# A change to a kernel

A Trainium2 kernel in Tile. Each change is traced through the code before it is run; then its result is given, and at the end why.

## The inputs

From the reference program:

~~~python
D_MODEL = 1024
BATCH = 1
SEQ = 256
DEPTH = 1
CHUNK = 64
D_CONV = D_MODEL
CONV_WIDTH = 31
D_SGU = D_MODEL
SGU_BLOCK = 128
SGU_GROUPS = 8
SGU_GROUP_DIM = D_SGU // SGU_GROUPS
D_IN = 2 * D_CONV + 2 * D_SGU + 2 * D_MODEL
SPLITS = (D_CONV, 2 * D_CONV, 2 * D_CONV + 2 * D_SGU, 2 * D_CONV + 2 * D_SGU + D_MODEL)
N_EXPERTS = 32
TOP_K = 4
D_EXPERT = D_MODEL
SWIGLU_LIMIT = 7.0
SWIGLU_ALPHA = 1.702
MOE_BLOCK = 128
LN_EPS = 1e-5
DEEPNORM_ALPHA = float((2 * DEPTH) ** 0.25)
DEEPNORM_BETA = float((8 * DEPTH) ** -0.25)
kernel_name = "hybrid_conv_sgu_moe_deepnorm_adaln"
_drawn_inputs = setup_inputs
def setup_inputs(seed: int = 0) -> dict:
    key = jax.random.key(seed)
    ks = jax.random.split(key, 32)
    L, D = DEPTH, D_MODEL
    return {
        "x": _normal(ks[0], (BATCH, SEQ, D), 1.0),
        "c": _normal(ks[1], (BATCH, D), 1.0),
        "w_mod": _normal(ks[2], (L, D, 6 * D), 0.5 * D ** -0.5),
        "b_mod": _normal(ks[3], (L, 6 * D), 0.02),
        "w_in": _normal(ks[4], (L, D, D_IN), D ** -0.5),
        "b_in": _normal(ks[5], (L, D_IN), 0.02),
        "conv_w": _normal(ks[6], (L, CONV_WIDTH, D_CONV), CONV_WIDTH ** -0.5),
        "conv_b": _normal(ks[7], (L, D_CONV), 0.02),
        "ln_a_g": 1.0 + _normal(ks[8], (L, D_CONV), 0.05),
        "ln_a_b": _normal(ks[9], (L, D_CONV), 0.02),
        "w_a": _normal(ks[10], (L, D_CONV, D), D_CONV ** -0.5),
        "b_a": _normal(ks[11], (L, D), 0.02),
        "ln_v_g": 1.0 + _normal(ks[12], (L, D_SGU), 0.05),
        "ln_v_b": _normal(ks[13], (L, D_SGU), 0.02),
        "w_s": _normal(ks[14], (L, SGU_GROUPS, SGU_BLOCK, SGU_BLOCK), SGU_BLOCK ** -0.5),
        "b_s": 1.0 + _normal(ks[15], (L, SGU_GROUPS, SGU_BLOCK), 0.1),
        "w_b": _normal(ks[16], (L, D_SGU, D), D_SGU ** -0.5),
        "b_b": _normal(ks[17], (L, D), 0.02),
        "w_out": _normal(ks[18], (L, D, D), DEEPNORM_BETA * D ** -0.5),
        "b_out": _normal(ks[19], (L, D), 0.02),
        "post1_g": 1.0 + _normal(ks[20], (L, D), 0.05),
        "post1_b": _normal(ks[21], (L, D), 0.02),
        "w_router": _normal(ks[22], (L, D, N_EXPERTS), D ** -0.5),
        "b_router": _normal(ks[23], (L, N_EXPERTS), 0.01),
        "w_gu": _normal(ks[24], (L, N_EXPERTS, D, 2 * D_EXPERT), D ** -0.5),
        "b_gu": _normal(ks[25], (L, N_EXPERTS, 2 * D_EXPERT), 0.02),
        "w_dn": _normal(ks[26], (L, N_EXPERTS, D_EXPERT, D), DEEPNORM_BETA * D_EXPERT ** -0.5),
        "b_dn": _normal(ks[27], (L, N_EXPERTS, D), 0.02),
        "post2_g": 1.0 + _normal(ks[28], (L, D), 0.05),
        "post2_b": _normal(ks[29], (L, D), 0.02),
    }
def setup_inputs(seed=0):
    import zlib
    import numpy as np
    out = dict(_drawn_inputs(seed))
    spreads = {}
    factors = {'b_mod': 4.417,
     'b_in': 8.0,
     'conv_b': 8.0,
     'ln_a_g': 24.209,
     'ln_a_b': 49.231,
     'b_a': 36.194,
     'ln_v_g': 25.128,
     'ln_v_b': 53.924,
     'b_s': 7.572,
     'b_b': 39.865,
     'b_out': 8.0,
     'b_router': 31.959,
     'b_gu': 26.384,
     'b_dn': 8.0,
     'post2_b': 2.931}
    for name, (base, spread) in spreads.items():
        noise = np.random.default_rng([zlib.crc32(name.encode()), seed]).standard_normal(out[name].shape)
        drawn = base * np.exp(spread * noise) if base else spread * noise
        out[name] = __import__('jax').numpy.asarray(drawn.astype(out[name].dtype))
    for name, factor in factors.items():
        out[name] = (out[name] * factor).astype(out[name].dtype)
    return out
~~~

## The kernel

This version passes the check below. Parts that the changes do not touch are left out, as marked.

~~~python
from contextlib import ExitStack
import concourse.bass as bass
import concourse.tile as tile
from concourse import mybir
from concourse.bass import ds
from concourse.masks import make_identity
from concourse._compat import with_exitstack
F32 = mybir.dt.float32
F32R = mybir.dt.float32r
I32 = mybir.dt.int32
U32 = mybir.dt.uint32
AF = mybir.ActivationFunctionType
ALU = mybir.AluOpType
ET = mybir.EngineType
PSUM = bass.MemoryType.PSUM
P = 128
T = 256
NT = 2
D = 1024
KC = 8
E = 32
TOPK = 4
TAPS = 31
PADL = TAPS - 1
NJOB = 40
NSTATIC = 31
NMAX = 39
LN_EPS = 1e-5
ALPHA = float(2.0 ** 0.25)
SW_A = 1.702
OFF = 1000.0
C_CONVB, C_LNAG, C_LNAB, C_BA, C_BB, C_LNVG, C_LNVB, C_BIN = 31, 32, 33, 34, 35, 36, 37, 38
NPAR = 44
NAT_V = (0, 2, 3)
NAT_U = (0, 2, 3)
NAT_G = (0, 2, 3)
NAT_B = ()
NAT_A = ()
NAT_O = ()
NAT_E = ()
AHEAD = 2
NSPL = 2
N_RAW, N_HI, N_LO = 4, 9, 5
MANUAL = {ET.DVE}
@with_exitstack
def kernel_body(ctx, tc, a, out):
    nc = tc.nc
    pe, ve, sc, gp, sp = nc.tensor, nc.vector, nc.scalar, nc.gpsimd, nc.sync
    const = ctx.enter_context(tc.tile_pool(name="const", bufs=1))
    rawp = ctx.enter_context(tc.tile_pool(name="rawp", bufs=N_RAW))
    hip = ctx.enter_context(tc.tile_pool(name="hip", bufs=N_HI))
    lop = ctx.enter_context(tc.tile_pool(name="lop", bufs=N_LO))
    a8 = ctx.enter_context(tc.tile_pool(name="a8", bufs=8))
    yap = ctx.enter_context(tc.tile_pool(name="yap", bufs=1))
    sm = ctx.enter_context(tc.tile_pool(name="sm", bufs=2))
    big = ctx.enter_context(tc.tile_pool(name="big", bufs=3, space=PSUM))
    msp = ctx.enter_context(tc.tile_pool(name="msp", bufs=2, space=PSUM))
    mix = ctx.enter_context(ExitStack())
    rows = mix.enter_context(tc.tile_pool(name="rows", bufs=5))
    tmp = mix.enter_context(tc.tile_pool(name="tmpm", bufs=2))
    uid = [0]
    def nm(s):
        uid[0] += 1
        return f"{s}_{uid[0]}"
    def A8(shape, dt=F32, name="a8"):
        return a8.tile(shape, dt, name=nm(name), tag="a8")
    def BIG():
        return big.tile([P, D], F32, name=nm("big"), tag="big")
    def MS():
        return msp.tile([P, 512], F32, name=nm("ms"), tag="ms")
    def ROW(name, n=P):
        return rows.tile([n, D], F32, name=nm(name), tag="row")
    def f(t):
        return t.bitcast(F32)
    def split(src, hi, lo):
        sc.copy(hi, src)
        ve.tensor_tensor(lo, src, f(hi), op=ALU.subtract)
    def raw_tile():
        return rawp.tile([P, 2 * D], F32, name=nm("raw"), tag="raw")
    def bc_ap(ap, n):
        return bass.AP(tensor=ap.tensor, offset=ap.offset, ap=[[0, P], [1, n]])
    def bcast_pair(n0, n1, eng):
        t = A8([P, 2, D], name="pair")
        for i, n in enumerate((n0, n1)):
            eng.dma_start(t[:, i], bc_ap(a[n], D))
        return t
    class Chunk:
        def __init__(self, load, native):
            self.load, self.native = load, native
            self.raw = self.hi = self.lo = None
    chunks = []
    issued = [0]
    def chunk(i):
        while issued[0] <= min(i + AHEAD, len(chunks) - 1):
# ... lines 95 to 97 left out
            if not c.native:
                c.hi, c.lo = [], []
                for q in range(NSPL):
                    n = 2 * D // NSPL
                    hi = hip.tile([P, n], F32R, name=nm("hi"), tag="hi")
                    lo = lop.tile([P, n], F32R, name=nm("lo"), tag="lo")
                    split(c.raw[:, q * n:(q + 1) * n], hi, lo)
                    for o in range(0, n, D):
                        c.hi.append(hi[:, o:o + D])
                        c.lo.append(lo[:, o:o + D])
        return chunks[i]
    def load_rows2(w, c0, ci):
        raw = raw_tile()
        sp.dma_start(raw.rearrange("p (k c) -> p k c", k=2),
                     w[ci * 256:(ci + 1) * 256, c0:c0 + D].rearrange("(k p) c -> p k c", p=P))
        return raw
    seq = {}
    def push_block(key, w, c0, native):
        seq[key] = len(chunks)
        for ci in range(4):
            chunks.append(Chunk(lambda ci=ci: load_rows2(w, c0, ci), ci in native))
    for b, nat in ((1, ()), (0, ()), (3, NAT_V), (2, NAT_U), (5, NAT_G), (4, NAT_G)):
        push_block(("in", b), a["w_in"][0], b * D, nat)
    push_block("b", a["w_b"][0], 0, NAT_B)
    push_block("a", a["w_a"][0], 0, NAT_A)
    push_block("out", a["w_out"][0], 0, NAT_O)
    st = [dict() for _ in range(NMAX)]
    def expert_reg(j):
        if "e" not in st[j]:
            st[j]["e"] = sp.value_load(ints[0:1, j:j + 1], min_val=0, max_val=E - 1)
        return st[j]["e"]
    def load_gu(j, k):
        raw = raw_tile()
        if j == 0:
            src = a["w_gu"][0, 0, k * P:(k + 1) * P]
        else:
            src = a["w_gu"][0, ds(expert_reg(j), 1), k * P:(k + 1) * P].rearrange("o p c -> p (o c)")
        sp.dma_start(raw, src)
        return raw
    def load_dn(j, ci):
        raw = raw_tile()
        if j == 0:
            src = a["w_dn"][0, 0, ci * 256:(ci + 1) * 256].rearrange("(k p) c -> p k c", p=P)
        else:
            src = a["w_dn"][0, ds(expert_reg(j), 1), ci * 256:(ci + 1) * 256].rearrange("o (k p) c -> p (o k) c", p=P)
        sp.dma_start(raw.rearrange("p (k c) -> p k c", k=2), src)
        return raw
    def push_gu(j):
        seq["gu", j] = len(chunks)
        for k in range(KC):
            chunks.append(Chunk(lambda k=k: load_gu(j, k), k in NAT_E))
    def push_dn(j):
        seq["dn", j] = len(chunks)
        for ci in range(4):
            chunks.append(Chunk(lambda ci=ci: load_dn(j, ci), False))
    for j in range(NSTATIC):
        push_gu(j)
        if j:
            push_dn(j - 1)
    push_dn(NSTATIC - 1)
    crow = tmp.tile([KC, P], F32, name="crow", tag="m2")
    sp.dma_start(crow, a["c"][0].rearrange("(k p) -> k p", p=P))
    ident = const.tile([P, P], F32, name="ident")
    make_identity(nc, ident)
    ones = const.tile([P, P], F32, name="ones")
    gp.memset(ones, 1.0)
    csil = tmp.tile([KC, P], F32, name="csil", tag="m2")
    sc.activation(csil, crow, AF.Silu)
    condT = const.tile([P, KC], F32, name="condT")
    pc = MS()
    pe.transpose(pc[:, :KC], csil, ident[:KC, :KC])
    ve.tensor_copy(condT, pc[:, :KC])
    def mod_chunk(part, k):
        raw = raw_tile()
        sp.dma_start(raw, a["w_mod"][0, k * P:(k + 1) * P, part * 2048:(part + 1) * 2048])
        return raw
    def mod_acc(part):
        acc = A8([P, 2048], name="macc")
        gp.memset(acc, 0.0)
        gp.dma_start(acc[0:1], a["b_mod"][0:1, part * 2048:(part + 1) * 2048])
        return acc
    def mod_add(acc, raw, k):
        ve.scalar_tensor_tensor(acc, raw, condT[:, k:k + 1], acc, op0=ALU.mult, op1=ALU.add)
# ... lines 181 to 190 left out
    onesD = const.tile([P, P], F32, name="onesD")
    gp.memset(onesD, 1.0 / D)
    jp = tmp.tile([P, P], F32, name="jp", tag="m2")
    gp.iota(jp, pattern=[[1, P]], base=0, channel_multiplier=-1, allow_small_or_imprecise_dtypes=True)
    iota_s = const.tile([P, P], F32, name="iota_s")
    gp.iota(iota_s, pattern=[[1, P]], base=1, channel_multiplier=0, allow_small_or_imprecise_dtypes=True)
    pio = const.tile([P, 1], F32, name="pio")
    gp.iota(pio, pattern=[[0, 1]], base=0, channel_multiplier=1, allow_small_or_imprecise_dtypes=True)
    eps = const.tile([P, 1], F32, name="eps")
    gp.memset(eps, LN_EPS)
    rep = const.tile([E, P], F32, name="rep")
    gp.iota(rep.rearrange("p (q e) -> p q e", q=4), pattern=[[0, 4], [1, E]], base=0, channel_multiplier=-1,
            allow_small_or_imprecise_dtypes=True)
    gp.tensor_scalar(rep, rep, 0.0, None, op0=ALU.is_equal)
    hmask = const.tile([P, 2], F32, name="hmask")
# ... lines 206 to 208 left out
    triu = const.tile([P, P], F32, name="triu")
    gp.tensor_scalar(triu, jp, 0.0, None, op0=ALU.is_ge)
    strict = const.tile([E, E], F32, name="strict")
    gp.tensor_scalar(strict, jp[:E, :E], 0.0, None, op0=ALU.is_gt)
    dshift = const.tile([P, P], F32, name="dshift")
    gp.tensor_tensor(dshift, jp, jp, op=ALU.mult)
    gp.tensor_scalar(dshift, dshift, 4096.0, None, op0=ALU.is_equal)
    pio1 = const.tile([P, 1], F32, name="pio1")
    gp.tensor_scalar(pio1, pio, OFF + 1.0, None, op0=ALU.add)
    hi64 = const.tile([P, 1], F32, name="hi64")
    gp.tensor_scalar(hi64, pio, 64.0, -64.0, op0=ALU.is_ge, op1=ALU.mult)
    e0 = const.tile([E, 1], F32, name="e0")
    gp.tensor_scalar(e0, pio[:E], 0.0, None, op0=ALU.is_equal)
    iota_j = const.tile([E, NJOB], F32, name="iota_j")
    gp.tensor_scalar(iota_j, iota_s[:E, :NJOB], -1.0, None, op0=ALU.add)
    def ln_stats(src):
        bst = sm.tile([P, 2, 6], F32, name=nm("bst"), tag="bst")
        for i in range(2):
            ve.bn_stats(bst[:, i], src[:, i * 512:(i + 1) * 512])
        mv = sm.tile([P, 2], F32, name=nm("mv"), tag="mv")
        ve.bn_aggr(mv, bst)
        rs = sm.tile([P, 1], F32, name=nm("rs"), tag="rs")
        sc.activation(rs, mv[:, 1:2], AF.Sqrt, bias=eps, scale=1.0)
        ve.reciprocal(rs, rs)
        return mv[:, 0:1], rs
    def ln_plain(dst, src):
        mu, rs = ln_stats(src)
        ve.tensor_scalar(dst, src, mu, rs, op0=ALU.subtract, op1=ALU.mult)
    def ln_affine(dst, src, g, b):
        mu, rs = ln_stats(src)
        ve.scalar_tensor_tensor(dst, src, mu, g, op0=ALU.subtract, op1=ALU.mult)
        ve.scalar_tensor_tensor(dst, dst, rs, b, op0=ALU.mult, op1=ALU.add)
    ps0, ps1 = BIG(), BIG()
    outs = [t_[:, n * 512:(n + 1) * 512] for t_ in (ps0, ps1) for n in range(2)]
    for k in range(KC):
        if k:
            raws.append(mod_chunk(0, k))
        if k == 2:
            for t in range(NT):
                ln_plain(xs[:, t], xs[:, t])
        if k in (1, 3, 5):
            mod_add(acc, raws[k], k)
            continue
        if k == KC - 1:
            for n in range(4):
                pe.matmul(outs[n], lhsT=ones, rhs=acc[:, n * 512:(n + 1) * 512], start=False, stop=False)
        for n in (2, 3, 0, 1):
            pe.matmul(outs[n], lhsT=condT[:, k:k + 1].to_broadcast([P, P]), rhs=raws[k][:, n * 512:(n + 1) * 512],
                      start=k == 0, stop=k == KC - 1)
    for t in range(NT):
        ve.scalar_tensor_tensor(xs[:, t], ps1, 1.0, xs[:, t], op0=ALU.add, op1=ALU.mult)
        ve.tensor_tensor(xs[:, t], xs[:, t], ps0, op=ALU.add)
    hT = A8([P, KC, T], name="hT")
    hT_hi = A8([P, KC, T], F32R, "hThi")
    hT_lo = A8([P, KC, T], F32R, "hTlo")
    for kk in range(KC // 2):
        ps = MS()
        for i in range(2):
            k = kk * 2 + i
            for t in range(NT):
                pe.transpose(ps[:, i * T + t * P:i * T + (t + 1) * P], xs[:, t, k * P:(k + 1) * P], ident)
        k2s = slice(kk * 2, kk * 2 + 2)
        sc.copy(hT[:, k2s].rearrange("p k t -> p (k t)"), ps)
        split(hT[:, k2s], hT_hi[:, k2s], hT_lo[:, k2s])
    par = const.tile([P, KC, NPAR], F32, name="par")
    pt = MS()
    for k in range(KC):
        pe.transpose(pt[:, k * NPAR:(k + 1) * NPAR], prow[:, k * P:(k + 1) * P], ident[:NPAR, :NPAR])
    sc.copy(par, pt[:, :KC * NPAR].rearrange("p (k c) -> p k c", k=KC))
    def bcol(n, c):
        return par[:, n, c:c + 1]
    bgq = []
    def bg_step(budget):
        while bgq and budget > 0:
            cost, fn = bgq.pop(0)
            fn()
            budget -= cost
    def gemm_T(base, af, ahi, alo):
        accs = [BIG(), BIG()]
        for ci in range(4):
            ck = chunk(base + ci)
            for k2 in range(2):
                k = 2 * ci + k2
                for n in range(KC):
                    o = accs[n // 4][:, (n % 4) * T:(n % 4 + 1) * T]
                    s = slice(n * P, (n + 1) * P)
                    b0 = k == 0 and n % 2 == 0
                    b1 = k == KC - 1 and n % 2 == 1
                    if ck.native:
                        pe.matmul(o, lhsT=ck.raw[:, k2 * D + n * P:k2 * D + (n + 1) * P], rhs=af[:, k], start=b0, stop=b1)
                    else:
                        pe.matmul(o, lhsT=ck.hi[k2][:, s], rhs=ahi[:, k], start=b0, stop=False)
                        pe.matmul(o, lhsT=ck.hi[k2][:, s], rhs=alo[:, k], start=False, stop=False)
# ... lines 302 to 304 left out
    def z_block(b):
        return gemm_T(seq["in", b], hT, hT_hi, hT_lo)
    g1, sh2, sc2 = ROW("g1"), ROW("sh2"), ROW("sc2")
    g2c = const.tile([P, D], F32, name="g2c")
    modst = {}
    def mod1_add(k):
        if k == 0:
            modst["a1"] = mod_acc(1)
        mod_add(modst["a1"], mod_chunk(1, k), k)
    def mod1_fin():
        for h, r in enumerate((g1, sh2)):
            for n in range(2):
                ps = MS()
                c = h * D + n * 512
                pe.matmul(ps, lhsT=ones, rhs=modst["a1"][:, c:c + 512], start=True, stop=True)
                sc.copy(r[:, n * 512:(n + 1) * 512], ps)
    def mod_row_half(q, ci):
        raw = raw_tile()
        sp.dma_start(raw.rearrange("p (k c) -> p k c", k=2),
                     a["w_mod"][0, ci * 256:(ci + 1) * 256, q * D:(q + 1) * D].rearrange("(k p) c -> p k c", p=P))
        return raw
    def mod_sc2_add(ci):
        if ci == 0:
            modst["a2"] = ROW("sacc")
            gp.memset(modst["a2"], 0.0)
            gp.dma_start(modst["a2"][0:1], a["b_mod"][0:1, 4 * D:5 * D])
        raw = mod_row_half(4, ci)
        for k2 in range(2):
            mod_add(modst["a2"], raw[:, k2 * D:(k2 + 1) * D], 2 * ci + k2)
    def mod_sc2_fin():
        for n in range(2):
            ps = MS()
            pe.matmul(ps, lhsT=ones, rhs=modst["a2"][:, n * 512:(n + 1) * 512], start=True, stop=True)
            sc.activation(sc2[:, n * 512:(n + 1) * 512], ps, AF.Identity, bias=ones[:, 0:1], scale=1.0)
    def mod_g2(ci):
        if ci == 0:
            modst["g2"] = BIG()
            modst["b2"] = ROW("bg2", 1)
            gp.dma_start(modst["b2"], a["b_mod"][0:1, 5 * D:6 * D])
        pg = modst["g2"]
        raw = mod_row_half(5, ci)
        for k2 in range(2):
            k = 2 * ci + k2
            for n in range(2):
                pe.matmul(pg[:, n * 512:(n + 1) * 512], lhsT=condT[:, k:k + 1].to_broadcast([P, P]),
                          rhs=raw[:, k2 * D + n * 512:k2 * D + (n + 1) * 512], start=k == 0, stop=False)
        if ci == 3:
            for n in range(2):
                pe.matmul(pg[:, n * 512:(n + 1) * 512], lhsT=ones[0:1, :], rhs=modst["b2"][:, n * 512:(n + 1) * 512],
                          start=False, stop=True)
            sc.copy(g2c, pg)
# ... lines 356 to 362 left out
    ya = yap.tile([P, KC, PADL + T], F32, name="ya", tag="ya")
# ... lines 364 to 367 left out
    def conv(n, t0, t1):
        for t in range(t0, t1):
            if t == 0:
                ve.tensor_scalar(cT[:, n], ya[:, n, 0:T], bcol(n, 0), bcol(n, C_CONVB), op0=ALU.mult, op1=ALU.add)
            else:
                ve.scalar_tensor_tensor(cT[:, n], ya[:, n, t:t + T], bcol(n, t), cT[:, n], op0=ALU.mult, op1=ALU.add)
# ... lines 374 to 379 left out
    wsT = rows.tile([P, KC, P], F32, name="wsT", tag="row")
    for h in range(2):
        ps = MS()
# ... lines 383 to 389 left out
        ps = MS()
        pe.matmul(ps, lhsT=ones, rhs=wsT[:, h * 4:h * 4 + 4].rearrange("p g i -> p (g i)"), start=True, stop=True)
# ... lines 392 to 414 left out
    for gg in range(KC // 2):
        ps = MS()
        m2 = tmp.tile([P, 512], F32, name=nm("m2"), tag="m2")
# ... lines 418 to 428 left out
        ve.tensor_tensor(u2, u2, m2, op=ALU.mult)
# ... lines 430 to 442 left out
    rstd = tmp.tile([P, T], F32, name="rstd", tag="m2")
    def lna_mean():
        pm = MS()
        for n in range(KC):
            pe.matmul(pm[:, :T], lhsT=onesD, rhs=cT[:, n], start=n == 0, stop=n == KC - 1)
        for h in range(2):
            hs = slice(h * 4, h * 4 + 4)
            ve.tensor_tensor(cT[:, hs], cT[:, hs], pm[:, None, :T].to_broadcast([P, 4, T]), op=ALU.subtract)
            sc.activation(sq[:, hs], cT[:, hs], AF.Square)
    def lna_var():
        pv = MS()
        for n in range(KC):
            pe.matmul(pv[:, :T], lhsT=onesD, rhs=sq[:, n], start=n == 0, stop=n == KC - 1)
        sc.activation(rstd, pv[:, :T], AF.Sqrt, bias=eps, scale=1.0)
        ve.reciprocal(rstd, rstd)
    def lna_out(h):
        hs = slice(h * 4, h * 4 + 4)
        ve.tensor_tensor(cT[:, hs], cT[:, hs], rstd[:, None, :].to_broadcast([P, 4, T]), op=ALU.mult)
        for n in range(h * 4, h * 4 + 4):
            sc.activation(cT[:, n], cT[:, n], AF.Silu, bias=bcol(n, C_LNAB), scale=bcol(n, C_LNAG))
        split(cT[:, hs], ca_hi[:, hs], ca_lo[:, hs])
    bgq += [(9.0, lna_mean), (9.0, lna_var), (9.0, lambda: lna_out(0)), (9.0, lambda: lna_out(1))]
    z = gemm_T(seq["b"], uT, sb_hi, sb_lo)
    bg_step(100.0)
    bgq += [(2.3, lambda ci=ci: mod_sc2_add(ci)) for ci in range(4)] + [(0.0, mod_sc2_fin)]
    for n in range(KC):
        ve.scalar_tensor_tensor(sgb[:, n], z[n], bcol(n, C_BB), sgb[:, n], op0=ALU.add, op1=ALU.mult)
# ... lines 470 to 472 left out
    for n in range(KC):
        ve.scalar_tensor_tensor(sga[:, n], z[n], bcol(n, C_BA), sga[:, n], op0=ALU.add, op1=ALU.mult)
        if n % 2:
            n2 = slice(n - 1, n + 1)
            ve.tensor_tensor(sga[:, n2], sga[:, n2], sgb[:, n2], op=ALU.add)
            split(sga[:, n2], m_hi[:, n2], m_lo[:, n2])
    yo = [BIG(), BIG()]
    for ci in range(4):
        ck = chunk(seq["out"] + ci)
        for k2 in range(2):
            k = 2 * ci + k2
            for t in range(NT):
                ts_ = slice(t * P, (t + 1) * P)
                for n in range(2):
                    o = yo[t][:, n * 512:(n + 1) * 512]
                    s = slice(n * 512, (n + 1) * 512)
                    if ck.native:
                        pe.matmul(o, lhsT=sga[:, k, ts_], rhs=ck.raw[:, k2 * D + n * 512:k2 * D + (n + 1) * 512],
                                  start=k == 0, stop=k == KC - 1)
                    else:
                        pe.matmul(o, lhsT=m_hi[:, k, ts_], rhs=ck.hi[k2][:, s], start=k == 0, stop=False)
                        pe.matmul(o, lhsT=m_lo[:, k, ts_], rhs=ck.hi[k2][:, s], start=False, stop=False)
                        pe.matmul(o, lhsT=m_hi[:, k, ts_], rhs=ck.lo[k2][:, s], start=False, stop=k == KC - 1)
        bg_step(6.4 if ck.native else 2.6)
    bg_step(100.0)
    bo = ROW("bo")
    gp.dma_start(bo, bc_ap(a["b_out"], D))
    p1 = bcast_pair("post1_g", "post1_b", gp)
    x1 = A8([P, NT, D], name="x1")
    gp.dma_start(x1, a["x"][0].rearrange("(t p) d -> p t d", p=P))
    ve.tensor_tensor(bo, bo, g1, op=ALU.mult)
    for t in range(NT):
        ve.scalar_tensor_tensor(x1[:, t], x1[:, t], ALPHA, bo, op0=ALU.mult, op1=ALU.add)
    h2 = A8([P, NT, D], name="h2")
    h2_hi = A8([P, NT, D], F32R, "h2hi")
    h2_lo = A8([P, NT, D], F32R, "h2lo")
    for t in range(NT):
        ve.tensor_tensor(h2[:, t], yo[t], g1, op=ALU.mult)
        ve.tensor_tensor(x1[:, t], x1[:, t], h2[:, t], op=ALU.add)
        ln_affine(x1[:, t], x1[:, t], p1[:, 0], p1[:, 1])
        ln_affine(h2[:, t], x1[:, t], sc2, sh2)
        split(h2[:, t], h2_hi[:, t], h2_lo[:, t])
    mod_g2(0)
    wr = rows.tile([P, KC, P], F32, name="wr", tag="row")
    gp.memset(wr, 0.0)
    gp.dma_start(wr[:, :, 0:E], a["w_router"][0].rearrange("(k p) e -> p k e", p=P))
    br = const.tile([P, E], F32, name="br")
    gp.dma_start(br, bc_ap(a["b_router"], E))
    h2T = A8([P, KC, T], name="h2T")
    for kk in range(KC // 2):
        ps = MS()
        for i in range(2):
            k = kk * 2 + i
            for t in range(NT):
                pe.transpose(ps[:, i * T + t * P:i * T + (t + 1) * P], h2[:, t, k * P:(k + 1) * P], ident)
        sc.copy(h2T[:, kk * 2:kk * 2 + 2].rearrange("p k t -> p (k t)"), ps)
    pl = MS()
    for t in range(NT):
        for k in range(KC):
# ... lines 532 to 534 left out
    mask = const.tile([P, NT, E], F32, name="mask")
    comb = const.tile([P, NT, E], F32, name="comb")
    for t in range(NT):
        lg = sm.tile([P, E], F32, name=nm("lg"), tag="lg")
        ve.tensor_tensor(lg, pl[:, t * P:t * P + E], br, op=ALU.add)
        v8 = sm.tile([P, 8], F32, name=nm("v8"), tag="v8")
        ve.max(v8, lg)
        i8 = sm.tile([P, 8], U32, name=nm("i8"), tag="i8")
        ve.max_index(i8, v8, lg)
        i8f = sm.tile([P, 8], F32, name=nm("i8f"), tag="i8f")
        ve.tensor_scalar(i8f, i8, 1.0, None, op0=ALU.add)
# ... lines 546 to 548 left out
        ng = sm.tile([P, 1], F32, name=nm("ng"), tag="ng")
        ve.tensor_scalar(ng, v8[:, 0:1], -1.0, None, op0=ALU.mult)
        ex = sm.tile([P, E], F32, name=nm("ex"), tag="ex")
        sc.activation(ex, lg, AF.Exp, bias=ng, scale=1.0)
        su = sm.tile([P, 1], F32, name=nm("su"), tag="su")
        ve.scalar_tensor_tensor(ex, ex, 1.0, mask[:, t], op0=ALU.mult, op1=ALU.mult, accum_out=su)
        ve.reciprocal(su, su)
        ve.tensor_scalar(comb[:, t], ex, su, None, op0=ALU.mult)
    pcn = MS()
    for t in range(NT):
        pe.matmul(pcn[:E, 0:P], lhsT=mask[:, t], rhs=ones, start=t == 0, stop=t == NT - 1)
    cnt = const.tile([E, 1], F32, name="cnt")
    ve.tensor_copy(cnt, pcn[:E, 0:1])
    nj = const.tile([E, 1], F32, name="nj")
    ve.tensor_scalar(nj, cnt, 0.0, e0, op0=ALU.is_gt, op1=ALU.max)
    ve.scalar_tensor_tensor(nj, cnt, float(P), nj, op0=ALU.is_gt, op1=ALU.add)
    pst = MS()
    pe.matmul(pst[:E, 0:P], lhsT=strict, rhs=nj.to_broadcast([E, P]), start=True, stop=True)
    start = const.tile([E, 1], F32, name="start")
# ... lines 568 to 572 left out
    pos = const.tile([P, NT, E], F32, name="pos")
    ve.scalar_tensor_tensor(pos, pr[:, 0:2 * E].rearrange("p (t e) -> p t e", t=NT), OFF, mask, op0=ALU.add, op1=ALU.mult)
    endj = const.tile([E, 1], F32, name="endj")
    ve.tensor_tensor(endj, start, nj, op=ALU.add)
    J = const.tile([E, P], F32, name="J")
    gp.memset(J, 0.0)
    JR = const.tile([E, NJOB], F32R, name="JR")
    ge = sm.tile([E, NJOB], F32, name="ge", tag="ge")
    ve.tensor_scalar(ge, iota_j, start, None, op0=ALU.is_ge)
    ve.scalar_tensor_tensor(J[:, :NJOB], iota_j, endj, ge, op0=ALU.is_lt, op1=ALU.mult)
    rhs = const.tile([E, P], F32, name="jrhs")
    gp.memset(rhs, 0.0)
    bas = sm.tile([E, NJOB], F32, name="bas", tag="ge")
    ve.tensor_scalar(bas, iota_j, start, float(P), op0=ALU.subtract, op1=ALU.mult)
    ve.tensor_tensor(rhs[:, 0:NJOB], bas, J[:, :NJOB], op=ALU.mult)
    ncn = sm.tile([E, NJOB], F32, name="ncn", tag="ge")
# ... lines 589 to 594 left out
    bc = const.tile([P, P], F32, name="bc")
    ve.tensor_copy(bc, pb[:, 0:P])
    base_b = bc[:, 0:NJOB]
    fA = const.tile([P, NJOB], F32, name="fA")
    ve.tensor_scalar(fA, bc[:, NJOB:2 * NJOB], 64.0, None, op0=ALU.is_gt)
    posT = const.tile([E, T], F32R, name="posT")
    combT = const.tile([E, T], F32, name="combT")
    pp = MS()
    for t in range(NT):
        pe.transpose(pp[:E, t * P:(t + 1) * P], pos[:, t], ident)
        pe.transpose(pp[:E, T + t * P:T + (t + 1) * P], comb[:, t], ident)
    ve.tensor_copy(posT, pp[:E, 0:T])
    pj = MS()
    for t in range(NT):
        pe.matmul(pj[:, t * P:(t + 1) * P], lhsT=f(posT)[:, t * P:(t + 1) * P], rhs=J, start=True, stop=True)
    P1 = const.tile([P, NT, NJOB], F32, name="P1")
    PL = const.tile([P, NT, NJOB], F32, name="PL")
    offl = sm.tile([P, NJOB], F32, name="offl", tag="off")
    ve.tensor_scalar(offl, fA, 3936.0, 64.0, op0=ALU.mult, op1=ALU.add)
    for t in range(NT):
        ve.scalar_tensor_tensor(P1[:, t], pj[:, t * P:t * P + NJOB], -OFF, base_b, op0=ALU.add, op1=ALU.subtract)
        ve.tensor_tensor(PL[:, t], P1[:, t], offl, op=ALU.add)
    ints = const.tile([1, 2 * NJOB + 1 + NJOB // 2], I32, name="ints")
# ... lines 618 to 620 left out
    fB = const.tile([P, NJOB], F32, name="fB")
    ve.tensor_scalar(fB, bc[:, NJOB:2 * NJOB], 64.0, None, op0=ALU.is_le)
    tgtA = const.tile([P, NJOB], F32, name="tgtA")
    ve.tensor_scalar(tgtA, base_b, pio1, None, op0=ALU.add)
    tgt = const.tile([P, NJOB], F32, name="tgt")
    ve.scalar_tensor_tensor(tgt, fB, hi64, tgtA, op0=ALU.mult, op1=ALU.add)
    ve.tensor_copy(JR, J[:, :NJOB])
    ve.tensor_copy(combT, pp[:E, T:2 * T])
    mod_g2(2)
    mod_g2(3)
    braw = A8([P, D], name="braw")
    for r in range(4):
        gp.dma_start(braw[r * E:(r + 1) * E], a["b_gu"][0, :, (r % 2) * D:(r % 2 + 1) * D])
    ve.tensor_scalar(braw, braw, hmask[:, 1:2], None, op0=ALU.add)
    bgu = const.tile([P, D], F32R, name="bgu")
    ve.tensor_copy(bgu, braw)
    ve.tensor_tensor(bgu[64:P], braw[64:P], f(bgu)[64:P], op=ALU.subtract)
    pq = MS()
    pe.matmul(pq[:, 0:P], lhsT=rep, rhs=J, start=True, stop=True)
    JQ = const.tile([P, NJOB, 2, 2], F32, name="JQ")
    for h in range(2):
        ve.tensor_scalar(JQ[:, :, h, 0], pq[:, 0:NJOB], hmask[:, h:h + 1], None, op0=ALU.mult)
        ve.tensor_tensor(JQ[:, :, h, 1], JQ[:, :, h, 0], fA, op=ALU.mult)
    bdn = A8([E, D], name="bdn")
    gp.dma_start(bdn, a["b_dn"][0])
    y = A8([P, NT, D], name="y")
    for t in range(NT):
        for n in range(2):
            ps = MS()
            pe.matmul(ps, lhsT=combT[:, t * P:(t + 1) * P], rhs=bdn[:, n * 512:(n + 1) * 512], start=True, stop=True)
            sc.copy(y[:, t, n * 512:(n + 1) * 512], ps)
    mix.close()
    tmp = ctx.enter_context(tc.tile_pool(name="tmp", bufs=2))
    def mm512(outs, lhsT, w, start=False, stop=False):
        for n, o in enumerate(outs):
            pe.matmul(o, lhsT=lhsT, rhs=w[:, n * 512:(n + 1) * 512], start=start, stop=stop)
    def halves(t_):
        return [t_[:, n * 512:(n + 1) * 512] for n in range(2)]
    def gather(p):
        js = [j for j in (2 * p, 2 * p + 1) if j < NMAX]
        oh = tmp.tile([P, NT, 2 * P], F32R, name=nm("oh"), tag="oh", bufs=2)
        ol = tmp.tile([P, NT, 2 * P], F32R, name=nm("ol"), tag="ol", bufs=1)
        S = A8([P, KC, 2, P], F32R, "S")
        for t in range(NT):
            for i, j in enumerate(js):
                gp.tensor_scalar(oh[:, t, i * P:(i + 1) * P], iota_s, P1[:, t, j:j + 1], None, op0=ALU.is_equal)
                gp.tensor_scalar(ol[:, t, i * P:(i + 1) * P], iota_s, PL[:, t, j:j + 1], None, op0=ALU.is_equal)
        for i, j in enumerate(js):
            sel = tmp.tile([P, 2, 2, 64], F32R, name=nm("sel"), tag="sel", bufs=3)
            gp.tensor_copy(sel, JQ[:, j, :, :, None].to_broadcast([P, 2, 2, 64]))
            st[j].update(S=S, i=i, oh=oh, sel=sel.rearrange("p h a s -> p h (a s)"))
        def unit(kk):
            box = []
            def mm():
                box.append(MS())
                for i in range(2):
                    k = kk * 2 + i
                    for q, (hs, o_) in enumerate(((h2_hi, oh), (h2_lo, ol))):
                        for t in range(NT):
                            pe.matmul(box[0][:, i * T:(i + 1) * T], lhsT=hs[:, t, k * P:(k + 1) * P], rhs=o_[:, t],
                                      start=q == 0 and t == 0, stop=q == 1 and t == NT - 1)
            return [mm, lambda: sc.copy(S[:, kk * 2:kk * 2 + 2].rearrange("p k i s -> p (k i s)"), box[0])]
        return [unit(kk) for kk in range(KC // 2)]
    def gather_lo(p):
        S3 = A8([P, KC, 2, P], F32R, "S3")
        for j in (2 * p, 2 * p + 1):
            if j < NMAX:
                st[j]["S3"] = S3
        oh = st[2 * p]["oh"]
        fl = ints[0:1, 2 * NJOB + 1 + p:2 * NJOB + 2 + p]
        rv = nc.values_load(fl, engines=(ET.PE, ET.Activation), min_val=0, max_val=2)
        with tc.If(rv > 0):
            for kk in range(KC // 2):
                ps = MS()
                for i in range(2):
                    k = kk * 2 + i
                    for t in range(NT):
                        pe.matmul(ps[:, i * T:(i + 1) * T], lhsT=h2_lo[:, t, k * P:(k + 1) * P], rhs=oh[:, t],
                                  start=t == 0, stop=t == NT - 1)
                sc.copy(S3[:, kk * 2:kk * 2 + 2].rearrange("p k i s -> p (k i s)"), ps)
    def slot_weights(j, target):
        box = []
        def mm():
            box.append(MS())
            pe.matmul(box[0][:, 0:T], lhsT=JR[:, j:j + 1].to_broadcast([E, P]), rhs=posT, start=True, stop=True)
            pe.matmul(box[0][:, T:2 * T], lhsT=J[:, j:j + 1].to_broadcast([E, P]), rhs=combT, start=True, stop=True)
        def out_():
            st[j]["ohT"] = ohT = tmp.tile([P, T], F32, name=nm("ohT"), tag="ohT", bufs=3)
            sc.mul(ohT, box[0][:, T:2 * T], 1.0 / SW_A)
            ve.scalar_tensor_tensor(ohT, box[0][:, 0:T], target[:, j:j + 1], ohT, op0=ALU.is_equal, op1=ALU.mult)
        return [mm, out_]
    def gate_up_out(s):
        s["g"] = g = yap.tile([P, 2 * D], F32, name=nm("g"), tag="ya")
        for n in range(2):
            sc.copy(g[:, n * D:(n + 1) * D], s["ps"][n])
    waiting, active = [], []
    def tick():
        for u_ in active:
            u_.pop(0)()
        active[:] = [u_ for u_ in active if u_]
    def begin():
        if waiting and not active:
            u_ = waiting.pop(0)
            u_.pop(0)()
            if u_:
                active.append(u_)
    def flush():
        while waiting or active:
            tick()
            begin()
    def flush_active():
        while active:
            tick()
    def run_gu(j):
        s = st[j]
        s["ps"] = [BIG(), BIG()]
        S, i = s["S"], s["i"]
        outs = [halves(t_) for t_ in s["ps"]]
        todo = []
        for k in range(KC):
            ck = chunk(seq["gu", j] + k)
            tick()
            todo.append((k, ck))
            for h in range(2):
                if ck.native:
                    mm512(outs[h], f(S)[:, k, i], ck.raw[:, h * D:(h + 1) * D], start=k == 0)
                else:
                    mm512(outs[h], S[:, k, i], ck.hi[h], start=k == 0)
            if not ck.native:
                for h in range(2):
                    mm512(outs[h], S[:, k, i], ck.lo[h])
            begin()
            if k % 2 == 0:
                continue
            with tc.If(s["a"] > 0):
                for kk, ck in todo:
                    for h in range(2):
                        if ck.native:
                            mm512(outs[h], f(s["S3"])[:, kk, i], ck.raw[:, h * D:(h + 1) * D])
                        else:
                            mm512(outs[h], s["S3"][:, kk, i], ck.hi[h])
            todo = []
        for h in range(2):
            mm512(outs[h], s["sel"][:, h], bgu, stop=True)
        active.append([lambda: gate_up_out(s)])
    def swiglu_in(pss, x):
        r = slice(x * 64, x * 64 + 64)
        gt = tmp.tile([P, 4, 64], F32, name=nm("gt"), tag="gt", bufs=2)
        ut = tmp.tile([P, 4, 64], F32, name=nm("ut"), tag="ut", bufs=1)
        ve.tensor_scalar(gt, pss[0][:, :, r], 7.0, None, op0=ALU.min)
        sc.activation(gt, gt, AF.Silu, scale=SW_A)
        ve.tensor_scalar(ut, pss[1][:, :, r], 8.0, -6.0, op0=ALU.min, op1=ALU.max)
        return gt, ut
    def swiglu_out(dst, gu):
        dst = gu[0] if dst is None else dst
        ve.tensor_tensor(dst, gu[1], gu[0], op=ALU.mult)
        return dst
    def to_channels(g, rhs_, hh):
        pss = []
        for part in range(2):
            ps = MS()
            for i in range(4):
                c = part * KC + hh * 4 + i
                pe.matmul(ps[:, i * P:(i + 1) * P], lhsT=g[:, c * P:(c + 1) * P], rhs=rhs_, start=True, stop=True)
            pss.append(ps.rearrange("p (c s) -> p c s", c=4))
        return pss
    def fold_units(j):
        s = st[j]
        def unit(hh):
            c4 = slice(hh * 4, hh * 4 + 4)
            box = []
            def mm():
                if hh == 0:
                    s["Sd"] = A8([P, 2, KC, P], F32R, "Sd")
                    s["fold"] = fold = tmp.tile([P, P], F32, name=nm("fold"), tag="fold")
                    gp.tensor_scalar(fold, dshift, fB[:, j:j + 1], None, op0=ALU.mult)
                    gp.tensor_tensor(fold, fold, ident, op=ALU.add)
                box.append(to_channels(s["g"], s["fold"], hh))
            def act1():
                box.append(swiglu_in(box[0], 0))
            def act2():
                Sd = s["Sd"]
                act = swiglu_out(None, box[1])
                sc.copy(Sd[:, 0, c4, 0:64], act)
                ve.tensor_tensor(Sd[:, 0, c4, 64:P], act, f(Sd)[:, 0, c4, 0:64], op=ALU.subtract)
                with tc.If(s["av"] > 0):
                    act = swiglu_out(None, swiglu_in(box[0], 1))
                    sc.copy(Sd[:, 1, c4, 0:64], f(Sd)[:, 0, c4, 64:P])
                    sc.copy(Sd[:, 0, c4, 64:P], act)
                    ve.tensor_tensor(Sd[:, 1, c4, 64:P], act, f(Sd)[:, 0, c4, 64:P], op=ALU.subtract)
            return [mm, act1, act2]
        return [unit(hh) for hh in range(2)]
    def run_dn(j):
        s = st[j]
        pd = BIG()
        outs = halves(pd)
        Sd = s["Sd"]
        todo = []
        for ci in range(4):
            ck = chunk(seq["dn", j] + ci)
            tick()
            for h in range(2):
                k = 2 * ci + h
                todo.append((k, ck.hi[h]))
                mm512(outs, Sd[:, 0, k], ck.hi[h], start=k == 0)
                if k < KC - 1:
                    mm512(outs, Sd[:, 0, k], ck.lo[h])
            begin()
            if ci % 2 == 0:
                continue
            with tc.If(s["a"] > 0):
                for k, hi in todo:
                    mm512(outs, Sd[:, 1, k], hi)
            todo = []
        mm512(outs, Sd[:, 0, KC - 1], ck.lo[1], stop=True)
        active.append([lambda: dn_out(s, pd)])
    def dn_out(s, pd):
        s["ob"] = tmp.tile([P, D], F32, name=nm("ob"), tag="ob", bufs=2)
        sc.copy(s["ob"], pd)
    def scatter_units(js):
        def unit(t, n):
            yy = y[:, t, n * 512:(n + 1) * 512]
            box = []
            def mm():
                box.append(MS())
                for i, j in enumerate(js):
                    pe.matmul(box[0], lhsT=st[j]["ohT"][:, t * P:(t + 1) * P], rhs=st[j]["ob"][:, n * 512:(n + 1) * 512],
                              start=i == 0, stop=i == len(js) - 1)
            return [mm, lambda: ve.tensor_tensor(yy, yy, box[0], op=ALU.add)]
        return [unit(t, n) for t in range(NT) for n in range(2)]
    def flags(j):
        fl = ints[0:1, NJOB + 1 + j:NJOB + 2 + j]
        st[j]["a"] = pe.value_load(fl, min_val=0, max_val=1)
        st[j]["av"] = nc.values_load(fl, engines=(ET.DVE, ET.Activation), min_val=0, max_val=1)
    with tc.manual_schedule(engines=MANUAL):
        waiting += gather(0)
        flush()
        gather_lo(0)
        unsc = []
        for j in range(NSTATIC):
            flags(j)
            if j:
                waiting += fold_units(j - 1)
            if j % 2 == 1 and j + 1 < NSTATIC:
                waiting += gather((j + 1) // 2)
            if j % 2 == 0 and j:
                waiting += scatter_units(unsc)
                unsc = []
            if j:
                waiting.append(slot_weights(j - 1, tgt))
            run_gu(j)
            if j == 0:
                flush()
                continue
            if j % 2 == 1 and j + 1 < NSTATIC:
                flush_active()
                gather_lo((j + 1) // 2)
            run_dn(j - 1)
            unsc.append(j - 1)
        flush()
        last = NSTATIC - 1
        p2 = bcast_pair("post2_g", "post2_b", gp)
        waiting += fold_units(last) + [slot_weights(last, tgt)]
        if len(unsc) > 1:
            waiting += scatter_units(unsc)
            unsc = []
        flush()
        run_dn(last)
        waiting += scatter_units(unsc + [last])
        flush()
    def tail_job(j):
        s = st[j]
        oh = tmp.tile([P, NT, 2 * P], F32R, name=nm("oh"), tag="oh", bufs=2)
        for t in range(NT):
            for h in range(2):
                gp.tensor_scalar(oh[:, t, h * P:(h + 1) * P], iota_s, P1[:, t, j:j + 1], None, op0=ALU.is_equal)
        S = A8([P, KC, 2 * P], F32, "St")
        for kk in range(KC // 2):
            ps = MS()
            for i in range(2):
                k = kk * 2 + i
                for q, hs in enumerate((h2_hi, h2_lo)):
                    for t in range(NT):
                        pe.matmul(ps[:, i * T:(i + 1) * T], lhsT=hs[:, t, k * P:(k + 1) * P], rhs=oh[:, t],
                                  start=q == 0 and t == 0, stop=q == 1 and t == NT - 1)
            sc.copy(S[:, kk * 2:kk * 2 + 2].rearrange("p k s -> p (k s)"), ps)
        s["ps"] = [BIG(), BIG()]
        outs = [halves(t_) for t_ in s["ps"]]
        for k in range(KC):
            raw = load_gu(j, k)
            for h in range(2):
                mm512(outs[h], S[:, k, 0:P], raw[:, h * D:(h + 1) * D], start=k == 0)
        sel = tmp.tile([P, 2, 2, 64], F32R, name=nm("sel"), tag="sel", bufs=3)
        gp.tensor_copy(sel, JQ[:, j, :, 0:1, None].to_broadcast([P, 2, 2, 64]))
        for h in range(2):
            mm512(outs[h], sel[:, h].rearrange("p a s -> p (a s)"), bgu, stop=True)
        gate_up_out(s)
        aT = A8([P, KC, P], F32, "aT")
        for hh in range(2):
            pss = to_channels(s["g"], ident, hh)
            for x in range(2):
                swiglu_out(aT[:, hh * 4:hh * 4 + 4, x * 64:x * 64 + 64], swiglu_in(pss, x))
        pd = BIG()
        for ci in range(4):
            raw = load_dn(j, ci)
            for k2 in range(2):
                k = ci * 2 + k2
                mm512(halves(pd), aT[:, k], raw[:, k2 * D:(k2 + 1) * D], start=k == 0, stop=k == KC - 1)
        s["ob"] = tmp.tile([P, D], F32, name=nm("ob"), tag="ob", bufs=2)
        sc.copy(s["ob"], pd)
        waiting.append(slot_weights(j, tgtA))
        waiting.extend(scatter_units([j]))
        flush()
    njr = nc.values_load(ints[0:1, NJOB:NJOB + 1], min_val=0, max_val=NMAX)
    for j in range(NSTATIC, NMAX):
        with tc.If(njr > j):
            tail_job(j)
    for t in range(NT):
        ve.tensor_tensor(y[:, t], y[:, t], g2c, op=ALU.mult)
        ve.scalar_tensor_tensor(y[:, t], x1[:, t], ALPHA, y[:, t], op0=ALU.mult, op1=ALU.add)
        ln_affine(y[:, t], y[:, t], p2[:, 0], p2[:, 1])
        sp.dma_start(out[0, t * P:(t + 1) * P], y[:, t])
_INS = ["x", "c", "w_mod", "b_mod", "w_in", "b_in", "conv_w", "conv_b", "ln_a_g", "ln_a_b", "w_a", "b_a",
        "ln_v_g", "ln_v_b", "w_s", "b_s", "w_b", "b_b", "w_out", "b_out", "post1_g", "post1_b",
        "w_router", "b_router", "w_gu", "b_gu", "w_dn", "b_dn", "post2_g", "post2_b"]
def kernel(**inputs):
    import numpy as _np
    import concourse.bacc as _bacc
    import concourse.tile as _tile
    from concourse.bass_utils import run_bass_kernel_spmd as _run
    nc = _bacc.Bacc("TRN2", target_bir_lowering=False, num_devices=1)
    arrays, args = {}, {}
    for name in _INS:
        v = _np.ascontiguousarray(inputs[name])
        arrays[f"in_{name}_dram"] = v
        args[name] = nc.dram_tensor(f"in_{name}_dram", v.shape, mybir.dt.from_np(v.dtype), kind="ExternalInput").ap()
    o = nc.dram_tensor("out_0_dram", (1, T, D), F32, kind="ExternalOutput").ap()
    with _tile.TileContext(nc) as tc:
        kernel_body(tc, args, o)
    r = _run(nc, [arrays], core_ids=[0])
    return r.results[0]["out_0_dram"]
~~~

## The check

Each version is built for the chip and then run in the instruction-level simulator with its race detector on. The run must end, and the outputs must be finite and agree with the reference within bounds. A version can fail by a data race, a semaphore race, a deadlock, NaN or inf, wrong values, a read of memory that it has not written, or a refusal by the build. The simulator fills memory that was never written with NaN and refuses most reads of bytes that still belong to an earlier tile. Tile gives a tile its slot at its first write; tiles of one tag take their slots in the order in which the code first writes them, while other ready work may be reordered; a deadlock over slots is found when the kernel is built.

## Change 1, to the kernel above

~~~diff
--- before.py
+++ after.py
@@ -25,6 +25,7 @@
 NJOB = 40
 NSTATIC = 31
 NMAX = 39
+TAIL_JOBS = ((31,), (32, 33), (34, 35, 36, 37, 38))
 LN_EPS = 1e-5
 ALPHA = float(2.0 ** 0.25)
 SW_A = 1.702
@@ -39,6 +40,7 @@
 NAT_O = ()
 NAT_E = ()
 AHEAD = 2
+MOD_DVE = (1, 3)
 NSPL = 2
 N_RAW, N_HI, N_LO = 4, 9, 5
 MANUAL = {ET.DVE}
@@ -121,7 +123,7 @@
     push_block("b", a["w_b"][0], 0, NAT_B)
     push_block("a", a["w_a"][0], 0, NAT_A)
     push_block("out", a["w_out"][0], 0, NAT_O)
-    st = [dict() for _ in range(NMAX)]
+    st = [dict(last=j >= NSTATIC - 1) for j in range(NMAX)]
     def expert_reg(j):
         if "e" not in st[j]:
             st[j]["e"] = sp.value_load(ints[0:1, j:j + 1], min_val=0, max_val=E - 1)
@@ -238,6 +240,17 @@
         mu, rs = ln_stats(src)
         ve.scalar_tensor_tensor(dst, src, mu, g, op0=ALU.subtract, op1=ALU.mult)
         ve.scalar_tensor_tensor(dst, dst, rs, b, op0=ALU.mult, op1=ALU.add)
+    def ln_sum(dst, p_, q_, g, b, junk):
+        s1 = sm.tile([P, 1], F32, name=nm("s1"), tag="s1")
+        ve.scalar_tensor_tensor(dst, p_, 1.0, q_, op0=ALU.mult, op1=ALU.add, accum_out=s1)
+        ve.tensor_scalar(s1, s1, -1.0 / D, None, op0=ALU.mult)
+        s2 = sm.tile([P, 1], F32, name=nm("s2"), tag="s2")
+        sc.activation(junk, dst, AF.Square, bias=s1, scale=1.0, accum_out=s2)
+        rs = sm.tile([P, 1], F32, name=nm("rs"), tag="rs")
+        sc.activation(rs, s2, AF.Sqrt, bias=eps, scale=1.0 / D)
+        ve.reciprocal(rs, rs)
+        ve.scalar_tensor_tensor(dst, dst, s1, g, op0=ALU.add, op1=ALU.mult)
+        ve.scalar_tensor_tensor(dst, dst, rs, b, op0=ALU.mult, op1=ALU.add)
     ps0, ps1 = BIG(), BIG()
     outs = [t_[:, n * 512:(n + 1) * 512] for t_ in (ps0, ps1) for n in range(2)]
     for k in range(KC):
@@ -246,7 +259,7 @@
         if k == 2:
             for t in range(NT):
                 ln_plain(xs[:, t], xs[:, t])
-        if k in (1, 3, 5):
+        if k in MOD_DVE:
             mod_add(acc, raws[k], k)
             continue
         if k == KC - 1:
@@ -508,10 +521,11 @@
     h2_lo = A8([P, NT, D], F32R, "h2lo")
     for t in range(NT):
         ve.tensor_tensor(h2[:, t], yo[t], g1, op=ALU.mult)
-        ve.tensor_tensor(x1[:, t], x1[:, t], h2[:, t], op=ALU.add)
-        ln_affine(x1[:, t], x1[:, t], p1[:, 0], p1[:, 1])
-        ln_affine(h2[:, t], x1[:, t], sc2, sh2)
-        split(h2[:, t], h2_hi[:, t], h2_lo[:, t])
+        ln_sum(x1[:, t], h2[:, t], x1[:, t], p1[:, 0], p1[:, 1], h2[:, t])
+        mu, rs = ln_stats(x1[:, t])
+        ve.scalar_tensor_tensor(h2[:, t], x1[:, t], mu, sc2, op0=ALU.subtract, op1=ALU.mult)
+        ve.scalar_tensor_tensor(h2[:, t], h2[:, t], rs, sh2, op0=ALU.mult, op1=ALU.add)
+        sc.copy(h2_hi[:, t], h2[:, t])
     mod_g2(0)
     wr = rows.tile([P, KC, P], F32, name="wr", tag="row")
     gp.memset(wr, 0.0)
@@ -641,14 +655,11 @@
     for h in range(2):
         ve.tensor_scalar(JQ[:, :, h, 0], pq[:, 0:NJOB], hmask[:, h:h + 1], None, op0=ALU.mult)
         ve.tensor_tensor(JQ[:, :, h, 1], JQ[:, :, h, 0], fA, op=ALU.mult)
+    for t in range(NT):
+        ve.tensor_tensor(h2_lo[:, t], h2[:, t], f(h2_hi)[:, t], op=ALU.subtract)
     bdn = A8([E, D], name="bdn")
     gp.dma_start(bdn, a["b_dn"][0])
     y = A8([P, NT, D], name="y")
-    for t in range(NT):
-        for n in range(2):
-            ps = MS()
-            pe.matmul(ps, lhsT=combT[:, t * P:(t + 1) * P], rhs=bdn[:, n * 512:(n + 1) * 512], start=True, stop=True)
-            sc.copy(y[:, t, n * 512:(n + 1) * 512], ps)
     mix.close()
     tmp = ctx.enter_context(tc.tile_pool(name="tmp", bufs=2))
     def mm512(outs, lhsT, w, start=False, stop=False):
@@ -836,17 +847,35 @@
         active.append([lambda: dn_out(s, pd)])
     def dn_out(s, pd):
         s["ob"] = tmp.tile([P, D], F32, name=nm("ob"), tag="ob", bufs=2)
-        sc.copy(s["ob"], pd)
+        if s["last"]:
+            ve.tensor_tensor(s["ob"], pd, g2c, op=ALU.mult)
+        else:
+            sc.copy(s["ob"], pd)
+    bstf = const.tile([P, NT, 2, 6], F32, name="bstf")
     def scatter_units(js):
+        fin = js[0] >= NSTATIC - 1
         def unit(t, n):
             yy = y[:, t, n * 512:(n + 1) * 512]
             box = []
+            def add():
+                ve.tensor_tensor(yy, yy, box[0], op=ALU.add)
+                if fin:
+                    ve.bn_stats(bstf[:, t, n], yy)
             def mm():
                 box.append(MS())
                 for i, j in enumerate(js):
                     pe.matmul(box[0], lhsT=st[j]["ohT"][:, t * P:(t + 1) * P], rhs=st[j]["ob"][:, n * 512:(n + 1) * 512],
                               start=i == 0, stop=i == len(js) - 1)
-            return [mm, lambda: ve.tensor_tensor(yy, yy, box[0], op=ALU.add)]
+            return [mm, add]
+        return [unit(t, n) for t in range(NT) for n in range(2)]
+    def start_units():
+        def unit(t, n):
+            box = []
+            def mm():
+                box.append(MS())
+                pe.matmul(box[0], lhsT=combT[:, t * P:(t + 1) * P], rhs=bdn[:, n * 512:(n + 1) * 512],
+                          start=True, stop=True)
+            return [mm, lambda: sc.copy(y[:, t, n * 512:(n + 1) * 512], box[0])]
         return [unit(t, n) for t in range(NT) for n in range(2)]
     def flags(j):
         fl = ints[0:1, NJOB + 1 + j:NJOB + 2 + j]
@@ -857,10 +886,10 @@
         flush()
         gather_lo(0)
         unsc = []
+        last = NSTATIC - 1
         for j in range(NSTATIC):
             flags(j)
-            if j:
-                waiting += fold_units(j - 1)
+            waiting += fold_units(j - 1) if j else start_units()
             if j % 2 == 1 and j + 1 < NSTATIC:
                 waiting += gather((j + 1) // 2)
             if j % 2 == 0 and j:
@@ -875,18 +904,20 @@
             if j % 2 == 1 and j + 1 < NSTATIC:
                 flush_active()
                 gather_lo((j + 1) // 2)
+            if j == last:
+                flush()
+                waiting += fold_units(last) + [slot_weights(last, tgt)]
             run_dn(j - 1)
             unsc.append(j - 1)
+        flush_active()
+        p2 = bcast_pair("post2_g", "post2_b", gp)
+        waiting += scatter_units(unsc)
         flush()
-        last = NSTATIC - 1
-        p2 = bcast_pair("post2_g", "post2_b", gp)
-        waiting += fold_units(last) + [slot_weights(last, tgt)]
-        if len(unsc) > 1:
-            waiting += scatter_units(unsc)
-            unsc = []
-        flush()
+        for t in range(NT):
+            ve.tensor_tensor(y[:, t], y[:, t], g2c, op=ALU.mult)
+            ve.scalar_tensor_tensor(y[:, t], x1[:, t], ALPHA, y[:, t], op0=ALU.mult, op1=ALU.add)
         run_dn(last)
-        waiting += scatter_units(unsc + [last])
+        waiting += scatter_units([last])
         flush()
     def tail_job(j):
         s = st[j]
@@ -926,20 +957,26 @@
             for k2 in range(2):
                 k = ci * 2 + k2
                 mm512(halves(pd), aT[:, k], raw[:, k2 * D:(k2 + 1) * D], start=k == 0, stop=k == KC - 1)
-        s["ob"] = tmp.tile([P, D], F32, name=nm("ob"), tag="ob", bufs=2)
-        sc.copy(s["ob"], pd)
+        dn_out(s, pd)
         waiting.append(slot_weights(j, tgtA))
         waiting.extend(scatter_units([j]))
         flush()
     njr = nc.values_load(ints[0:1, NJOB:NJOB + 1], min_val=0, max_val=NMAX)
-    for j in range(NSTATIC, NMAX):
-        with tc.If(njr > j):
-            tail_job(j)
-    for t in range(NT):
-        ve.tensor_tensor(y[:, t], y[:, t], g2c, op=ALU.mult)
-        ve.scalar_tensor_tensor(y[:, t], x1[:, t], ALPHA, y[:, t], op0=ALU.mult, op1=ALU.add)
-        ln_affine(y[:, t], y[:, t], p2[:, 0], p2[:, 1])
-        sp.dma_start(out[0, t * P:(t + 1) * P], y[:, t])
+    for js in TAIL_JOBS:
+        with tc.If(njr > js[0]):
+            for j in js:
+                tail_job(j)
+    for t in range(NT):
+        mv = sm.tile([P, 2], F32, name=nm("mv"), tag="mv")
+        ve.bn_aggr(mv, bstf[:, t])
+        rs = sm.tile([P, 1], F32, name=nm("rs"), tag="rs")
+        sc.activation(rs, mv[:, 1:2], AF.Sqrt, bias=eps, scale=1.0)
+        ve.reciprocal(rs, rs)
+        ve.scalar_tensor_tensor(y[:, t], y[:, t], mv[:, 0:1], p2[:, 0], op0=ALU.subtract, op1=ALU.mult)
+        for n in range(2):
+            ns = slice(n * 512, (n + 1) * 512)
+            ve.scalar_tensor_tensor(y[:, t, ns], y[:, t, ns], rs, p2[:, 1, ns], op0=ALU.mult, op1=ALU.add)
+            sp.dma_start(out[0, t * P:(t + 1) * P, ns], y[:, t, ns])
 _INS = ["x", "c", "w_mod", "b_mod", "w_in", "b_in", "conv_w", "conv_b", "ln_a_g", "ln_a_b", "w_a", "b_a",
         "ln_v_g", "ln_v_b", "w_s", "b_s", "w_b", "b_b", "w_out", "b_out", "post1_g", "post1_b",
         "w_router", "b_router", "w_gu", "b_gu", "w_dn", "b_dn", "post2_g", "post2_b"]
~~~

### Trace

1. Hunks in order.
- `TAIL_JOBS`, `MOD_DVE`, `st[j]["last"]`: constants; k=5 of the modulation moves from DVE to PE.
- `ln_sum`: new sm tags s1, s2; `accum_out` on DVE and ACT; `junk` written.
- Post-1 block: `ln_sum` on x1, h2_hi written, h2_lo deferred.
- h2_lo written after JQ; the y initialisation leaves the mixer and becomes `start_units` (ms, y, bdn).
- `dn_out` multiplies by g2c on DVE for j≥30; `bstf` gets `bn_stats` when `fin`.
- Loop: at j=30 `flush()` and `fold_units(30)` come before `run_dn(29)`; p2 moves; y is scaled before `run_dn(last)`.
- Tail jobs are grouped under three Ifs; the final LN comes from bstf; half-row output DMAs.

2. Modulation. For k=5 the matmul adds `condT[:,5]` times `raws[5]` with start False. `acc` holds the bias plus k=1,3 and is added at k=7 through `ones`. Each k is counted once. The acc setup is left out.

3. `ln_sum(x1, h2, x1, g, b, h2)`. dst = h2·1 + x1, s1 = row sum, then −mean. ACT writes (dst−mean)² into h2, after DVE has read h2, and s2 = Σ. rs = 1/sqrt(s2/D+eps). Then (dst+s1)·g·rs+b is the LN. h2 is next fully rewritten from x1. Operands are SBUF fp32, and `bias=s1` is [P,1]. rs has bufs 2: each rs is consumed before the second one after it is written.

4. a8 slots (8) in the mixer. First-write order becomes p1, x1, h2, h2_hi, h2T, braw, h2_lo, bdn, y. Could h2 now live long enough to block? h2's last read is the h2_lo subtract. At that point x1, h2, h2_hi, h2_lo and braw are live, with h2T until the router finishes and p1 already released: at most 6 or 7. Releasing h2, h2T and braw needs no later a8 tile. h2_lo is first read in `gather(0)`, after its write.

5. a8 slots in the loop, j=0,1. Persistent: x1, h2_hi, h2_lo, y = 4. At j=0: S(0), S3(0), bdn, so 7 with y, first written in `start_units`. bdn is released by the `flush()` at j=0. At j=1: waiting = fold(0)×2, gather(1) units, slot_weights. S(0), S3(0), Sd(0), S(1) bring it to 8. S3(1) follows `run_gu(1)`, which releases S(0) and S3(0). No ninth tile arises here.

6. Timing of `waiting`. A two-step unit takes one k: `begin` runs step 1 and the next `tick` runs step 2. A fold unit starts at k0, act1 at k1, act2 at k2's tick, and the next fold begins at k2 and ends at k4's tick. At j=0 the four start units begin at k0..k3 and the copies end by k4. Scatter first touches y at j=2, so y is written before it is read.

7. j=29 and j=30. At j=29: fold(28) k0–k4, gather(15) units begin k4..k7, `flush_active`, `gather_lo(15)`, `run_dn(28)` begins slot_weights(28). unsc was emptied at j=28, then holds 27 and 28. At j=30: fold(29), scatter[27,28] begin k4..k7, slot_weights(29). ob(28): `dn_out(28)` is left in `active` and runs at k0's tick, before the scatter. Then `flush()` runs the last add, `gate_up_out(30)` and slot_weights(29).

8. `yap` has bufs 1: g(30) needs g(29) released. fold(29) finished at k4, so it is free. `run_dn(29)`: ci0 begins fold(30) hh0 and writes Sd(30); ci1 act1; ci2 act2 and begins hh1; ci3 act1. `flush_active` runs act2 and `dn_out(29)`. Live a8: 4 persistent, Sd(29), Sd(30); S(15) and S3(15) were released after `run_gu(30)`. p2 makes 7 at most. h2_hi and h2_lo stay for the tail.

9. PSUM. big has 3 slots: ps(30) pair released by `gate_up_out` in the flush, then pd(29). ms has 2 slots: the fold unit holds both until act2, and `begin` admits nothing while `active` is non-empty. hh1's mm at ci2 waits for hh0's act2, whose last reads of ms sit under `If(av)`. That If uses DVE and ACT and needs only earlier PE work. `If(a>0)` at ci1 and ci3 uses PE only, and its inputs Sd(29) and hi are written earlier. No cycle forms. hi slots in `chunk` are partly left out.

10. ohT (bufs 3) and ob (bufs 2). After `flush_active`, waiting = slot_weights(30), scatter[29]. ohT(27) and ohT(28) were released, so ohT(29) and ohT(30) fit. ob(27) and ob(28) were released in step 7; ob(29) is written before `scatter_units(unsc)` runs. ob(30) follows in the last flush: `tick` runs `dn_out` first, then `begin` runs the mm.

11. Arithmetic of the end. `st[29]["last"]` is False, so ob(29) is unscaled and added before `y·g2c`. `fin` for [29]: 29≥30 is false. Then y = y·g2c + α·x1. ob(30) = pd·g2c, scaled per column; the scatter mixes rows only, so the column scale commutes. `ve.tensor_tensor(ob, pd, g2c)` has one PSUM input, and pd spans 2 banks, like `yo[t]`. The Trainium skill (PSUM — Partial Sum Buffer) allows one PSUM tensor input per VectorE instruction. `fin` is true for [30], so all four `bstf[:, t, n]` are written unconditionally before `bn_aggr`. Tail jobs overwrite them after their own adds; a skipped If leaves y and bstf consistent.

12. Tail groups: can a job with j ≥ njr inside a taken group add garbage? For such j, `J[:, j]` = (j≥start)(j<endj) = 0 for all experts. P1 = 0 − 1000 − base, with base 0, so oh = 0 and S = 0. sel = 0, g = 0, silu(0)·ut = 0, pd = 0. ohT compares 0 with tgtA ≥ 1001, giving 0. y is unchanged. The expert index `ints[0, j]` is written in left-out lines. Static jobs up to 30 already read unused columns the same way; `ints` has NJOB=40 columns for it. With 1024 assignments over 32 experts, about 32 jobs is plausible, so job 31 may run, and 32/33 only if an expert exceeds 128 tokens.

13. Several jobs in one If. `expert_reg` is loaded per job inside its block, up to 5 SP registers in the last group. Each job is done with its tiles by the end of its own `flush()`: St, aT, g, ob, ohT, big. a8 live: x1 is now released early, so y, p2, h2_hi, h2_lo plus St and aT for two jobs make 8 at worst, and the earlier job's tiles free independently. oh (2), sel (3), ob (2) and ya (1) rotate in write order. `bstf` is allocated outside and written inside, as y is.

14. Final LN. `bstf[:, t]` is [P,2,6], the shape `ln_stats` aggregates. (y−mu)·g is computed per full row, ·rs+b per half, and four DMAs cover 256×1024. SBUF growth: bstf 96 bytes plus s1 and s2 slots, which is small.

15. Weighing. No certain fault was found. The riskiest new access is `bn_aggr(mv, bstf[:, t])`, closed by the unconditional `scatter_units([last])` with `fin` true. Remaining risk lies in slot waits around the Ifs at j=30 and multi-job If blocks at build. A pass is forecast.

Verdict before the run: it passes the check (chance of passing: 77 in 100).

### Result

The version deadlocked.

~~~text
DeadlockException: Deadlock detected!
Tile St_3233_16718 (needed by I-16712, BassTileConditionalBlock from kernel.py::966) is waiting for a slot of tag 'a8' of pool 'a8' (bufs=8); only 4 of that tag's slots are held (by h2hi_255_2391, h2lo_256_2392, pair_3080_15957, y_304_2649), but this control-flow block can't start until as many are free as its body uses.
If the tiles on a line above must be live at the same time, raise bufs= for their tag or give some of them another tag.
  line 995, in kernel: with _tile.TileContext(nc) as tc:
~~~

## Trying a fix

The message says the conditional block needing St_3233 cannot start: four of the eight a8 slots are held by h2hi, h2lo, p2 (pair_3080) and y. Counting names from pair_3080, with 43 per tail job, gives St 3104, 3147, 3190 and 3233 for jobs 31 to 34, so this is the third group. Each job writes two new a8 tiles, `St` and `aT`; the five-job body writes ten, so it asks for more than the four free slots before it starts. Releases inside the block come too late. The `TAIL_JOBS` line sets this off. A group may hold at most two jobs: four tiles. Splitting the last group supplies that and keeps the grouped guards; raising bufs would need SBUF that the printed lines do not establish.

~~~diff
--- before.py
+++ after.py
@@ -26,5 +26,5 @@
 NSTATIC = 31
 NMAX = 39
-TAIL_JOBS = ((31,), (32, 33), (34, 35, 36, 37, 38))
+TAIL_JOBS = ((31,), (32, 33), (34, 35), (36, 37), (38,))
 LN_EPS = 1e-5
 ALPHA = float(2.0 ** 0.25)
~~~

Every group now needs at most four a8 slots, exactly the four left beside the persistent tiles. The pair (32, 33) has the same demand and was not the block reported, which supports that count. Jobs 31 to 38 still run once each, and an unused job still adds zero. The margin is nil if another a8 tile stays held. A numeric fault hidden by the build failure remains possible, but no printed line shows one, so a pass is likely. Chance of passing: 88 in 100.

The patched version passed the check.

The run confirms that splitting the last group cures the slot shortage and that no second fault followed in the check; the patched version was not run on a chip. The start of the count, St 3104, rests on `chunk`, which is partly left out. The patch gives up part of the grouping: five guards instead of three, against eight before the change. Sharing one `St` and one `aT` per group in `tail_job` is another place to mend, not run.

## Why change 1 failed

The rule comes from the message: an If block "can't start until as many are free as its body uses". Before the change each If held one job, so it asked for 2 `a8` tiles against 3 free slots, with x1 also held. The patch cures the fault for the check with no slot to spare in the two-job groups. This is a slot limit met at build.

On a chip. The build stops while the instructions are being ordered, so no program exists and nothing reaches a chip.

The trace in hindsight. Step 13 visited the place and closed it wrongly: "y, p2, h2_hi, h2_lo plus St and aT for two jobs make 8 at worst, and the earlier job's tiles free independently". The four holders were right. The step assumed without checking that a block takes slots tile by tile, as straight-line code does, so that only two jobs count. Here, as the message puts it, the block instead "can't start until as many are free as its body uses".

The numbers were in the printed code: the step counted five jobs for SP registers but only two for `a8`. Step 15 listed "multi-job If blocks at build" as remaining risk, yet forecast a pass; the patched version keeps such blocks, but with no more than two jobs in each.

Step 8 has a harmless slip: the unit begun at ci0 does not write Sd(30) there. Its `mm` only makes the tile with `A8`; `act2` writes it first, at ci2, so the slot is taken then.

To carry over. When several loop trips are merged under one `tc.If`, and a tile that the body does not use holds a slot of a tag across the block, as p2 does here in `a8`, count for that tag the new tiles that the whole body writes, take the smaller of that count and `bufs`, and see that it is no more than `bufs` minus the slots held by tiles that live across the block. A tag that no outside tile holds may rotate inside the body: one `tail_job` writes twelve `raw` tiles with `N_RAW` at 4, and the patched version passed. Where outside tiles that the body does not use, as p2 here, hold part of a tag, do not count on reuse inside the body to close the gap.
